# A change to a kernel

A Trainium2 kernel in raw Bass. Each change is traced through the code before it is run; then its result is given, and at the end why.

## The inputs

From the reference program:

~~~python
D_MODEL = 2048
BATCH = 1
SEQ = 256
DEPTH = 1
CHUNK = 64
N_MIXERS = 4
CONV_KERNEL = 31
LN_EPS = 1e-5
RWKV_HEAD_DIM = 64
RWKV_HEADS = D_MODEL // RWKV_HEAD_DIM
DECAY_LORA = 96
AAA_LORA = 96
GATE_LORA = 256
GN_EPS = 64e-5
SHORT_KERNEL = 3
FOX_HEAD_DIM = 128
FOX_HEADS = D_MODEL // FOX_HEAD_DIM
Q_BLOCK = 128
D_FF = 4 * D_MODEL
RMS_EPS = 1e-6
D_MIX = D_MODEL
D_POOL = D_MIX // 2
POOL_WINDOWS = (2, 4, 8, 16)
N_POOL_GROUPS = len(POOL_WINDOWS)
POOL_GROUP = D_POOL // N_POOL_GROUPS
D_ATTN = D_MIX - D_POOL
N_HEADS = 8
HEAD_DIM = D_ATTN // N_HEADS
IDX_HEADS = 16
IDX_DIM = 64
INDEXER_SCALE = (IDX_HEADS * IDX_DIM) ** -0.5
MAX_TOPK = 256
N_BUCKETS = 32
MAX_DISTANCE = 128
PEER_HEADS = 8
PEER_KEYS = 128
N_EXPERTS = PEER_KEYS * PEER_KEYS
PEER_QDIM = 256
PEER_HALF = PEER_QDIM // 2
PEER_TOPK = 16
PEER_CHUNK = 128
ALPHA = (2 * DEPTH) ** 0.25
BETA = (8 * DEPTH) ** -0.25
NEG_INF = -1e30
D_IN = sum(SPLIT_SIZES)
_drawn_inputs = setup_inputs
def setup_inputs(seed=0):
    out = dict(first_inputs(seed))
    for name, value in second_inputs(seed + 1).items():
        if name != "x":
            out[name + "_2"] = value
    return out
def setup_inputs(seed=0):
    import zlib
    import numpy as np
    out = dict(_drawn_inputs(seed))
    spreads = {}
    factors = {'norm1_g': 3.041,
     'cc_b_in': 3.117,
     'cc_ln_g': 2.944,
     'cc_ln_b': 3.298,
     'ln2_b_2': 2.79,
     'norm2_g': 3.358,
     'cc_dw_b': 3.354,
     'cc_b_out': 3.996}
    for name, (base, spread) in spreads.items():
        noise = np.random.default_rng([zlib.crc32(name.encode()), seed]).standard_normal(out[name].shape)
        drawn = base * np.exp(spread * noise) if base else spread * noise
        out[name] = __import__('jax').numpy.asarray(drawn.astype(out[name].dtype))
    for name, factor in factors.items():
        out[name] = (out[name] * factor).astype(out[name].dtype)
    return out
~~~

## The kernel

This version passes the check below. Parts that the changes do not touch are left out, as marked.

~~~python
from contextlib import ExitStack
import concourse.bass as bass
from concourse import mybir
F32 = mybir.dt.float32
F32R = mybir.dt.float32r
U32 = mybir.dt.uint32
ACT = mybir.ActivationFunctionType
ALU = mybir.AluOpType
AX = mybir.AxisListType.X
P = 128
TOK = 256
NT = TOK // P
D = 2048
# ... lines 14 to 21 left out
ALPHA = 2 ** 0.25
# ... lines 23 to 31 left out
PEER_HEADS = 8
PEER_TOPK = 16
KEYS = 128
SLOTS = PEER_HEADS * PEER_TOPK
RING = 8
DENSE = 1472
CUTS = (0, 512, 1024, DENSE)
PIECES = len(CUTS) - 1
EARLY = CUTS[2]
REST = D - DENSE
# ... lines 42 to 47 stand in the diff
C_ID, C_ONE, C_IOTA, C_CAUSAL, C_CNT, C_HOT, C_ALPHA, C_END = 0, 128, 256, 384, 896, 1920, 2304, 2432
V_N1, V_N2, V_FIN, V_BV, V_BG, V_DWB, V_LNG, V_LNB, V_BOUT, V_L1G, V_L1B, V_PSC, V_END = (
    0, 16, 32, 48, 64, 80, 96, 112, 128, 144, 160, 176, 184)
PROJ_ORDER = (8, 9, 0, 1, 4, 5, 2, 3, 6, 7)
CHOSEN = ((0, 0, 0), (1, 0, 0), (0, 0, 1), (1, 0, 1), (0, 1), (0, 2), (0, 3), (1, 1), (1, 2), (1, 3))
SCORED = ((0, 0, 0), (1, 0, 0), (0, 0, 1), (1, 0, 1), (0, 1), (1, 1), (0, 2), (1, 2), (0, 3), (1, 3))
def build(nc, a, out):
    with ExitStack() as ctx:
        def sem(name):
            return ctx.enter_context(nc.semaphore(name))
        def at(name, offset, shape, dtype=F32):
            return nc.alloc_sbuf_tensor_at(name, [shape[0], *shape[1:]], dtype, offset=offset)
        KB = 1024
        base = (nc.sbuf_base + 63) // 64 * 64
        o_x, o_t, o_ah, o_al = base, base + 16 * KB, base + 32 * KB, base + 48 * KB
        o_raw, o_hi, o_lo = base + 64 * KB, base + 96 * KB, base + 112 * KB
        o_z = base + 128 * KB
        o_c = o_z + 64 * KB
        X = at("X", o_x, [P, KT, TOK])
# ... lines 67 to 76 left out
        VT = at("VT", o, [P, V_END]); o += V_END * 4
# ... lines 78 to 84 left out
        ident = cst[:, C_ID:C_ID + P]
        ones = cst[:, C_ONE:C_ONE + P]
        alpha_id = cst[:, C_ALPHA:C_ALPHA + P]
# ... lines 88 to 123 left out
        hnat = at("hnat", o_z + 16 * KB, [P, NT, D])
# ... lines 125 to 136 left out
        bpos = at("bpos", o, [P, 32], U32); o += 128
        bij = at("bij", o, [P, 2, 32], U32); o += 256
        bijf = at("bijf", o, [P, 2, 32]); o += 256
        assert o <= o_z + 64 * KB
        o = o_c + C_CAUSAL * 4
        eid = at("eid", o, [P, NT, SLOTS], U32); o += KB
        gate = at("gate", o, [P, NT, SLOTS]); o += KB
        dots = at("dots", o, [P, NT, SLOTS]); o += KB
        gelu = at("gelu", o, [P, NT, SLOTS]); o += KB
        coef = at("coef", o, [P, NT, SLOTS]); o += KB
        eijs = at("eijs", o, [P, NT, 2, SLOTS]); o += 2 * KB
        gsum = at("gsum", o, [P, NT, PEER_HEADS]); o += 64
        ering = at("ering", o, [P, 2, RING], U32); o += 64
        vring = at("vring", o, [P, 4, 2], U32); o += 32
# ... lines 151 to 161 stand in the diff
        def row(t, j):
# ... lines 163 to 169 stand in the diff
        g_lo = at("g_lo", o_z + v_bytes, [P, 2, NT, P], F32R)
# ... lines 171 to 177 stand in the diff
        v_lo = at("v_lo", o_z + 34 * KB, [P, V_SLOTS, DENSE], F32R)
        assert 34 * KB + (V_SLOTS + 1) * v_bytes <= 64 * KB
        gb = at("gb", base, [P, 2, D])
        y = at("y", base + 16 * KB, [P, NT, D])
        mixed = at("mixed", base + 32 * KB, [P, NT, D])
        def psum(name):
            return ctx.enter_context(nc.psum_tensor(name, [P, 512], F32))
        bank = [psum(f"bank{m}") for m in range(4)]
        misc = [psum(f"misc{m}") for m in range(4)]
        x_banks = misc + bank[1:4] + bank[0:1]
# ... lines 188 to 202 left out
        conv_step, dve_step, diag_ok, taps_ps = sems("conv_step", "dve_step", "diag_ok", "taps_ps")
        rsq_ok, hidh_ok, hid_ok = sems("rsq_ok", "hidh_ok", "hid_ok")
        NORMS = ("rms1", "lnc", "rms2", "rms3", "ln1")
        n_mean, n_meansb, n_cent, n_sq, n_var, n_eps, n_root, n_out, n_hi, n_op = (
# ... lines 207 to 215 left out
            "v_ps", "v_ok", "lg_ps", "lg_ok", "cen_ok", "exp_ok", "prob_ok")
        pT_ps, pT_ok, att_ps, att_hi, att_lo = sems("pT_ps", "pT_ok", "att_ps", "att_hi", "att_lo")
        subk_in, subT_ps, subT_ok, hn_ps, hn_ok = sems("subk_in", "subT_ps", "subT_ok", "hn_ps", "hn_ok")
        key_ps, key_ok, gcen_ok, gexp_ok, eid_ok = sems(
            "key_ps", "key_ok", "gcen_ok", "gexp_ok", "eid_ok")
        row_in = sems(*[f"row_in{j}" for j in range(RING)])
        row_used, ering_ok, gelu_ok, coef_ok = sems("row_used", "ering_ok", "gelu_ok", "coef_ok")
        keyT_ps, keyT_ok, coefT_ps, coefT_ok, oh_ok, quad_ps, mat_ok = sems(
# ... lines 224 to 229 stand in the diff
        gb_in, var_ok, rt_ok, y_ok, y_out = sems("gb_in", "var_ok", "rt_ok", "y_ok", "y_out")
        class Steps:
            def __init__(self, engine, semaphore):
                self.engine, self.semaphore, self.count = engine, semaphore, 0
            def __call__(self, instruction, hold=True):
                instruction.then_inc(self.semaphore, 1)
                self.count += 1
                if hold:
# ... lines 238 to 252 left out
        def _(sp):
# ... lines 254 to 258 left out
            def chunk(c, view, g, G):
                sp.wait_ge(lo_done, G * SUBS + (2 * c + 2 - SUBS))
                sp.dma_start(raw[:, c, :, :], view[bass.ds(g, 1), :, 4 * c:4 * c + 4, :]
                             .rearrange("o p k n -> (o p) k n")).then_inc(raw_in[c], 16)
            sp.dma_start(cst[:, 0:C_CAUSAL], a["table"][:, 0:C_CAUSAL]).then_inc(consts_in, 16)
# ... lines 264 to 269 left out
            sp.dma_start(cst[:, C_CAUSAL:C_END], a["table"][:, C_CAUSAL:C_END]).then_inc(cst2_in, 16)
            with sp.Fori(1, G_OUT) as g:
                for c in range(4):
                    sp.wait_ge(lo_done, g * SUBS + (2 * c + 2 - SUBS))
# ... lines 274 to 286 left out
            with sp.Fori(0, 4) as g:
# ... lines 288 to 291 left out
            for g in range(1, 4):
                G = G_QRY + g
                for c in range(4):
                    if c < 3:
                        sp.wait_ge(sub_used, (G - 1) * 7 + (2 * c + 2))
                    else:
                        sp.wait_ge(bank_done[3], G)
                    sp.dma_start(raw[:, c, :, :], w_qr[g, :, 4 * c:4 * c + 4, :]).then_inc(raw_in[c], 16)
# ... lines 300 to 307 stand in the diff
                    sp.wait_ge(piece_used, 12 * r + (3 * slot - 3))
                    value_rows(V_SLOTS * r + slot, slot)
            sp.wait_ge(glo_ok, KEYS)
            for i, name in enumerate(("ln2_g", "ln2_b")):
                sp.dma_start(gb[:, i, :], a[name].broadcast_to([P, D])).then_inc(gb_in, 16)
            for t in range(NT):
                for half in range(2):
                    cols = slice(half * D // 2, (half + 1) * D // 2)
                    sp.wait_ge(y_ok, 2 * t + half + 1)
                    sp.dma_start(out[0, t * P:(t + 1) * P, cols], y[:, t, cols]).then_inc(y_out, 16)
            sp.wait_ge(y_out, 2 * 16 * NT)
        @block.gpsimd
        def _(pool):
            def low_weights(first, end):
# ... lines 322 to 342 left out
            def gather(table, t, first, n):
                with pool.Fori(0, n // (2 * RING)) as r:
                    for half in range(2):
                        nc.gpsimd.tensor_copy(ering[:, half, :],
                                              eid[:, t, bass.ds((2 * r + half) * RING + first % SLOTS, RING)]
                                              ).then_inc(ering_ok, 1)
                        pool.wait_ge(ering_ok, 2 * r + (half + 1 + first // RING))
                        for j in range(RING):
                            pool.wait_ge(row_used, (2 * r + half) * RING + (first + j + 1))
                            pool.sem_inc(passed, 1)
                            pool.indirect_dma_start(row(t, j), None, table,
                                                    bass.IndirectOffsetOnAxis(ering[:, half, j:j + 1], 0)
                                                    ).then_inc(row_in[j], 16)
            for t in range(NT):
                pool.wait_ge(bank_done[3], G_END if t else G_QRY)
# ... lines 358 to 366 stand in the diff
                    pool.wait_ge(row_used, N * RING + (j + 1))
                    pool.sem_inc(passed, 1)
                nc.gpsimd.tensor_copy(vring[:, u, :],
                                      eid[:, t, bass.ds((Q - t * (SLOTS // RING)) * RING + 2 * u, 2)]
                                      ).then_inc(vring_ok, 1)
                pool.wait_ge(vring_ok, 4 * Q + (u + 1))
                pool.sem_inc(passed, 1)
                for j in (2 * u, 2 * u + 1):
# ... lines 375 to 382 stand in the diff
            half = SLOTS // RING
            for t in range(NT):
                with pool.Fori(1 if t == 0 else half, half * (t + 1)) as Q:
                    for u in range(4):
                        value_gathers(Q, u, t)
        @block.tensor
        def _(pe):
            def group(hi, lo, G, ready, base, step, order, hooks, both=None):
                for s in range(SUBS):
                    if s in hooks:
                        hooks[s]()
                    pe.wait_ge(ready, base + step * (s + 1))
# ... lines 395 to 423 left out
            for m in range(4):
                pe.sem_inc(bank_free[m], 1)
# ... lines 426 to 615 left out
                nc.tensor.matmul(misc[0][:, 0:TOK], ones, mix_sum[:], start=True, stop=True).then_inc(n_mean["ln1"], 1)
# ... lines 617 to 657 left out
            def second_head():
                pe.wait_ge(bank_free[3], G_QRY + 2)
                pe.wait_ge(hn_ok, 8)
                for t in range(NT):
                    score(misc[2 + t], t, 2, 2)
            def key_scores(g):
                def work():
                    pe.wait_ge(bank_free[3], G_QRY + g + 2)
                    if g != 2:
                        pe.wait_ge(key_ok, SCORED.index((1, g - 2) if g == 3 else (1, 0, 1)) + 1)
# ... lines 668 to 670 left out
            def first_queries(m):
                pe.wait_ge(bank_free[m], G_QRY + 1)
                for k in range(KT):
                    pe.wait_ge(n_out["ln1"], 2 * (k // 2) + 2)
# ... lines 675 to 680 left out
            def queries(G, hooks):
                for s in range(SUBS):
                    if s in hooks:
                        hooks[s]()
                    pe.wait_ge(n_out["ln1"], 2 * s + 2)
# ... lines 686 to 703 left out
            pe.wait_ge(key_ok, SCORED.index((1, 0, 0)) + 1)
# ... lines 705 to 708 left out
            for g in range(2, 4):
                queries(G_QRY + g, {2: key_scores(g - 1)})
            key_scores(3)()
            pe.sem_inc(quad_ps, 2)
            pe.sem_inc(piece_used, 2 * PIECES)
            def turn_keys(t):
                pe.wait_ge(eid_ok, CHOSEN.index((t, 3)) + 1)
                for k in range(2):
# ... lines 717 to 756 stand in the diff
                    pe.wait_ge(vlo_ok, 4 * R + (u + 1))
                    for c in range(PIECES):
                        cols = slice(CUTS[c], CUTS[c + 1])
                        vh, vl = v_hi[u % 2][:, cols], v_lo[:, u, cols]
                        for t in range(NT):
                            dst = acc[t][c][:, 0:CUTS[c + 1] - CUTS[c]]
                            gh, gl = g_hi[:, u % 2, t, :], g_lo[:, u % 2, t, :]
                            nc.tensor.matmul(dst, gh, vh, start=False, stop=False)
# ... lines 765 to 767 left out
            with pe.Fori(0, KEYS // 4 - 1) as R:
                value_products(R)
            value_products(KEYS // 4 - 1, final=True)
        @block.scalar
        def _(act):
            def round_sub(G, s, raw_count):
# ... lines 774 to 781 left out
                nc.scalar.copy(w_hi[:, s % 4], raw[:, s // 2, 2 * (s % 2):2 * (s % 2) + 2, :]).then_inc(hi_done, 1)
# ... lines 783 to 792 left out
            def squares(n, src, first, end):
                nc.scalar.activation(T[:, first:end, :], src[:, first:end, :], ACT.Square).then_inc(n_sq[n], 1)
            def first_mean(n, ps, out):
                act.wait_ge(n_mean[n], 1)
                nc.scalar.mul(out, ps, TO_MEAN).then_inc(n_meansb[n], 1)
            def rest_of_mean(n, ps, pair):
                act.wait_ge(n_mean[n], 2)
                nc.scalar.mul(pair[:, 0, :], ps, -1.0).then_inc(n_meansb[n], 1)
# ... lines 801 to 804 left out
            def rms_tiles(n, g, base):
                for m in range(4):
                    k = 4 * g + m
                    act.wait_ge(n_out[n], k + 1)
                    nc.scalar.copy(A_hi[:, k, :], T[:, k, :]).then_inc(n_hi[n], 1)
                    if base + k >= 4:
                        act.wait_ge(ssq_ok, base + k - 3)
# ... lines 812 to 815 left out
            for name, col in VEC:
                v = a[name].rearrange("(r c) -> r c", c=P) if name == "final_g" else a[name][0].rearrange("(r c) -> r c", c=P)
                act.dma_start(vrow[col % P:col % P + v.shape[0], col // P, :], v).then_inc(
# ... lines 819 to 843 left out
            def tap_diagonals(g, taps):
                for i in range(2):
                    for j in taps:
                        nc.scalar.activation(diag[:, i, j, :], ident, ACT.Copy,
                                             scale=dwT[:, bass.ds(2 * g + i, 1), j:j + 1].rearrange("p o j -> p (o j)")
# ... lines 849 to 898 left out
            for c, (first, end) in enumerate(CHUNKS):
                act.wait_ge(n_out["lnc"], c + 1)
                for k in range(first, end):
                    nc.scalar.activation(T[:, k, :], Z[:, k, :], ACT.Silu, bias=VT[:, V_LNB + k:V_LNB + k + 1],
                                         scale=VT[:, V_LNG + k:V_LNG + k + 1]).then_inc(silu_ok, 1)
# ... lines 904 to 1009 left out
            for p in range(2):
                act.wait_ge(pm_ok, 4 * p + 4)
                nc.scalar.copy(A_hi[:, 4 * p:4 * p + 4, :], proj[:, 4 * p:4 * p + 4, :]).then_inc(pm_hi, 1)
# ... lines 1013 to 1021 left out
            for s in range(3, SUBS):
# ... lines 1023 to 1025 left out
                if s > 4:
                    act.wait_ge(n_cent["ln1"], s - 4)
# ... lines 1028 to 1033 left out
            def query_out(g, m):
                act.wait_ge(bank_done[m], G_QRY + g + 1)
                nc.scalar.copy(qh[:, 4 * g + m, :], bank[m][:, 0:TOK]).then_inc(bank_free[m], 1)
# ... lines 1037 to 1039 left out
            def head_scores(h):
                for t in range(NT):
                    act.wait_ge(key_ps, SCORED.index((t, 0, h)) + 1)
                    scores(misc[2 * h + t], t, 2 * h, 2)
            def group_scores(g):
                for t in range(NT):
                    act.wait_ge(key_ps, SCORED.index((t, g)) + 1)
                    scores(misc[2 * (g % 2) + t], t, 4 * g, 4)
            def tokens_out(first):
                for r in range(first, first + 4):
                    act.wait_ge(hn_ps, r + 1)
                    nc.scalar.copy(hnat[:, r // 4, 512 * (r % 4):512 * (r % 4) + 512], misc[r % 4][:]).then_inc(hn_ok, 1)
# ... lines 1052 to 1054 left out
            nc.scalar.copy(subT[:], misc[3][:, 0:2 * P].rearrange("p (i k) -> p i k", i=2)).then_inc(subT_ok, 1)
            head_scores(0)
            query_out(0, 2)
            tokens_out(0)
            query_out(0, 3)
            tokens_out(4)
            head_scores(1)
            for g in range(1, 4):
                if g > 1:
                    group_scores(g - 1)
# ... lines 1065 to 1072 stand in the diff
                    for i in range(4):
                        nc.scalar.activation(hot[:, h, k, i, :], cst[:, C_IOTA:C_IOTA + KEYS], ACT.Abs,
                                             bias=neg_key[:, k, bass.ds(first + i, 1)]).then_inc(oh_ok, 1)
                act.wait_ge(oh_ok, 13 * q + 8)
                act.sem_inc(passed, 1)
                nc.scalar.activation(hot[:, h], hot[:, h], ACT.Relu, bias=cst[:, C_IOTA + 1:C_IOTA + 2], scale=-2.0
                                     ).then_inc(oh_ok, 1)
                act.wait_ge(oh_ok, 13 * q + 9)
# ... lines 1081 to 1097 stand in the diff
            def value_high(R, u, cols):
                if cols.start == 0:
                    act.wait_ge(part_in[u], 16 * R + 32)
                    act.wait_ge(piece_used, 12 * R + (3 * u + 2))
# ... lines 1102 to 1141 stand in the diff
                    weights_high(R, u)
                    value_high(R, u, late)
            load_table(ACT.Sqrt, 5)
            act.wait_ge(piece_used, 2 * PIECES + KEYS * PIECES)
            act.wait_ge(glo_ok, KEYS)
            act.wait_ge(row_used, (NT + 2) * (SLOTS // RING) * RING + RING)
            acc = ((bank[0], bank[1], misc[0]), (bank[2], bank[3], misc[1]))
            for t in range(NT):
                for c in range(PIECES):
                    nc.scalar.copy(mixed[:, t, CUTS[c]:CUTS[c + 1]], acc[t][c][:, 0:CUTS[c + 1] - CUTS[c]]
                                   ).then_inc(mixed_ok, 1)
                nc.scalar.copy(mixed[:, t, DENSE:D], rest[:, t, :]).then_inc(mixed_ok, 1)
# ... lines 1154 to 1157 left out
        def _(dve):
# ... lines 1159 to 1162 left out
            def normalise(n, src, sums, pair, scaled, low):
                def less_rest(c):
                    first, end = CHUNKS[c]
# ... lines 1166 to 1188 left out
            def low_part(n, c, src, hi, lo):
                first, end = CHUNKS[c]
                dve.wait_ge(n_hi[n], c + 1)
                V.tensor_tensor(lo[:, first:end, :], src[:, first:end, :], hi[:, first:end, :].bitcast(F32), ALU.subtract
                                ).then_inc(n_op[n], (end - first) // 2)
            def rms_tiles(n, g, gain, base):
# ... lines 1195 to 1198 left out
                for m in range(4):
                    k = 4 * g + m
                    dve.wait_ge(n_hi[n], k + 1)
                    V.tensor_tensor(A_lo[:, k, :], T[:, k, :], A_hi[:, k, :].bitcast(F32), ALU.subtract
                                    ).then_inc(n_op[n], 1)
# ... lines 1204 to 1213 left out
            for c in range(4):
                dve.wait_ge(part_in[c], 16)
                x1 = xnat[:, 1, 512 * c:512 * c + 512]
# ... lines 1217 to 1286 left out
            def conv_scaled(c):
                first, end = CHUNKS[c]
# ... lines 1289 to 1362 left out
            def keep_best(b):
                nk = P * (b + 1)
                dve.wait_ge(idx_acc, IDX_HEADS * (NT - b))
                src = score
                for _ in range(TOPK // 8):
                    step(V.max(top8[:], src[:, 0:nk]))
                    step(V.match_replace(work[:, 0:nk], top8[:], src[:, 0:nk], TAKEN))
                    src = work
# ... lines 1371 to 1389 left out
            for g, w in enumerate(WINDOWS):
                v = proj[:, 2 * g:2 * g + 2, :]
                src, d = 0, 1
                step(V.tensor_copy(pbuf[:, 0, :, 16:16 + TOK], v))
                while d < w:
                    step(V.tensor_tensor(pbuf[:, 1 - src, :, 16:16 + TOK], pbuf[:, src, :, 16:16 + TOK],
                                         pbuf[:, src, :, 16 - d:16 - d + TOK], ALU.add))
                    src, d = 1 - src, 2 * d
# ... lines 1398 to 1475 left out
            for m in range(4):
# ... lines 1477 to 1479 left out
                V.tensor_tensor(xk, bank[m][:, 0:TOK], xk, ALU.add).then_inc(bank_free[m], 1)
            def mix_scaled(c):
                first, end = CHUNKS[c]
                step(V.tensor_tensor(X[:, first:end, :], X[:, first:end, :], over_tiles(rstd[:], end - first), ALU.mult))
                for k in range(first, end):
                    V.tensor_scalar(X[:, k, :], X[:, k, :], VT[:, V_L1G + k:V_L1G + k + 1],
                                    VT[:, V_L1B + k:V_L1B + k + 1], ALU.mult, ALU.add).then_inc(n_out["ln1"], 1)
# ... lines 1487 to 1497 left out
            def choose(t, g, *head):
                dve.wait_ge(key_ok, SCORED.index((t, g, *head)) + 1)
# ... lines 1500 to 1521 left out
                mine = slice(16 * first, 16 * (first + n))
# ... lines 1523 to 1525 left out
                V.tensor_copy(eid[:, t, mine], eidf[:, 0:16 * n]).then_inc(eid_ok, 1)
# ... lines 1527 to 1529 left out
            def gates(t):
                g3 = gate[:, t, :].rearrange("p (h k) -> p h k", k=16)
                dve.wait_ge(gexp_ok, t + 1)
                step(V.tensor_reduce(gsum[:, t, :], g3, AX, ALU.add))
                step(V.reciprocal(gsum[:, t, :], gsum[:, t, :]))
                step(V.tensor_tensor(g3, g3, gsum[:, t, :].unsqueeze(2).broadcast_to([P, PEER_HEADS, 16]), ALU.mult))
            rounds = SLOTS // RING
            def expert_dots(t, first, n):
                for r in range(first, first + n):
                    N = r + t * rounds
                    for j in range(RING):
                        dve.wait_ge(row_in[j], 16 * N + 16)
                        V.tensor_tensor_reduce(out=row(t, j), in0=row(t, j), in1=hnat[:, t, :], scale=1.0,
                                               scalar=0.0, op0=ALU.mult, op1=ALU.add,
# ... lines 1544 to 1549 stand in the diff
                    dve.wait_ge(quad_ps, q + 1)
                    V.tensor_tensor(hot[:, h, 1], iota.unsqueeze(1).broadcast_to([P, 4, KEYS]),
                                    keyT[:, 1, bass.ds(8 * r + 4 * h, 4)].unsqueeze(2)
                                    .broadcast_to([P, 4, KEYS]), ALU.is_equal).then_inc(oh_ok, 1)
                    for i in range(4):
                        V.tensor_scalar(hot[:, h, 0, i, :], iota,
# ... lines 1556 to 1572 stand in the diff
                for j in (2 * u, 2 * u + 1):
                    dve.wait_ge(row_in[j], 16 * N + 16)
                    dve.wait_ge(row_used, N * RING + (RING + j))
                    V.scalar_tensor_tensor(rest[:, t, :], vrows[:, j, :],
                                           coef[:, t, bass.ds((R - t * rounds) * RING + j, 1)],
                                           rest[:, t, :], ALU.mult, ALU.add).then_inc(row_used, 1)
            choose(0, 0, 0)
            choose(1, 0, 0)
            choose(0, 0, 1)
            dve.wait_ge(hn_ok, 8)
            expert_dots(0, 0, 1)
            choose(1, 0, 1)
            expert_dots(0, 1, 1)
            choose(0, 1)
            expert_dots(0, 2, 2)
            choose(0, 2)
            expert_dots(0, 4, 3)
            choose(0, 3)
            dve.sem_inc(gcen_ok, 1)
            expert_dots(0, 7, 5)
            choose(1, 1)
# ... lines 1594 to 1617 stand in the diff
                weights_low(0, u)
# ... lines 1619 to 1624 stand in the diff
                        value_low(R, u)
                        gathered(R, t, u)
            dve.wait_ge(gb_in, 32)
            def norm_stats(t):
                f = fstat[:, t, :]
                for c in range(4):
                    dve.wait_ge(mixed_ok, 4 * t + min(c + 1 + c // 2, 4))
                    step(V.bn_stats(bn[:, t, c, :], mixed[:, t, 512 * c:512 * c + 512]), hold=c == 3)
# ... lines 1633 to 1636 left out
            for t in range(NT):
# ... lines 1638 to 1640 left out
                for half in range(2):
# ... lines 1642 to 1644 left out
                    V.scalar_tensor_tensor(y[:, t, cols], y[:, t, cols], f[:, 4:5], gb[:, 1, cols],
                                           ALU.mult, ALU.add).then_inc(y_ok, 1)
# ... lines 1647 to 1689 left out
~~~

## The check

Each version is built for the chip and then run in the instruction-level simulator with its race detector on. The run must end, and the outputs must be finite and agree with the reference within bounds. A version can fail by a data race, a semaphore race, a deadlock, NaN or inf, wrong values, a read of memory that it has not written, or a refusal by the build. The simulator fills memory that was never written with NaN and refuses most reads of bytes that still belong to an earlier tile.

## Change 1, to the kernel above

~~~diff
--- before.py
+++ after.py
@@ -42,6 +42,15 @@
 V_SLOTS = 4
 G_IN, G_OUT, G_MLP, G_PROJ, G_MIX, G_QRY, G_END = 0, 8, 12, 44, 54, 58, 62
 SUBS = 8
+PARTS = 4
+PART = TOK // 2 // PARTS
+HALF = SLOTS // 2
+SHARE = HALF // PARTS
+PART_ROWS = ("s0 s1 s2 s3 r0 r1 r2 r3 " * 2
+             + "s0 s1 s2 s3 x1 x2 r2 r3 " * 2
+             + "s0 s1 s2 s3 x1 x2 x3 s0 s1 s2 s3 x1 x2 x3 x4 s0 "
+             + "s1 s2 s3 x1 x2 x3 x4 s0 s1 s2 s3 x1 x3 x4 s0 s1").split()
+EARLY_STEPS = TOK // 2 // 4 + 2 * PART // 4
 SHIFT_TILES = 12
 TO_MEAN = -KT / SHIFT_TILES
 CHUNKS = ((0, 2), (2, 4), (4, 8), (8, 12), (12, 16))
@@ -151,11 +160,20 @@
         bn = at("bn", o, [P, NT, 4, 6]); o += 192
         fstat = at("fstat", o, [P, NT, 8]); o += 64
         assert o <= o_c + C_ALPHA * 4
-        o = o_c + C_END * 4 + V_END * 4
+        o = o_c + C_END * 4
+        pick = at("pick", o, [P, PARTS, P]); o += 2 * KB
         keyT = at("keyT", o, [P, 2, P]); o += KB
         coefT = at("coefT", o, [P, NT, P]); o += KB
-        eidf = at("eidf", o, [P, 32]); o += 128
         neg_key = at("neg_key", o, [P, 2, P]); o += KB
+        member = at("member", o, [P, PARTS]); o += 64
+        stack = at("stack", o, [P, PART]); o += 128
+        eid_half = at("eid_half", o, [P, HALF]); o += 256
+        eidf = eid_half[:, 0:32]
+        part_eid = at("part_eid", o, [P, HALF], U32); o += 256
+        part_gate = at("part_gate", o_z + 16 * KB - 1536, [P, PARTS, PARTS, SHARE])
+        part_coef = at("part_coef", o_z + 16 * KB - 512, [P, SLOTS])
+        hpart = (at("hpart0", o_z + 32 * KB, [P, D]), at("hpart1", o_z + 48 * KB, [P, D]))
+        assert o <= o_c + C_END * 4 + V_END * 4 + 5 * KB
         rows_split = at("rows_split", o_hi, [P, RING // 2, D])
         rows_act = at("rows_act", o_ah, [P, RING // 2, D])
         rows_raw = at("rows_raw", o_raw, [P, RING // 2, D])
@@ -163,7 +181,12 @@
             if j < RING // 2:
                 return rows_split[:, j, :]
             return (rows_raw if t else rows_act)[:, j - RING // 2, :]
-        wmat = at("wmat", base, [P, NT, KEYS, P])
+        part_row = {**{f"s{j}": rows_split[:, j, :] for j in range(4)}, **{f"r{j}": rows_raw[:, j, :] for j in range(4)},
+                    "x1": at("row_x1", o_z + 40 * KB, [P, D])[:], "x2": at("row_x2", o_z + 56 * KB, [P, D])[:],
+                    "x3": at("row_x3", o_z + 16 * KB, [P, D])[:], "x4": at("row_x4", o_z + 24 * KB, [P, D])[:]}
+        def last_use(name):
+            return TOK // 2 + HALF + max(n for n, used in enumerate(PART_ROWS) if used == name)
+        wmat = at("wmat", base, [P, NT * PARTS, KEYS, PART])
         hot = at("hot", o_z, [P, 2, 2, 4, KEYS])
         v_bytes = DENSE * 4
         v_hi = (at("v_hi0", o_z + 34 * KB + V_SLOTS * v_bytes, [P, DENSE], F32R), at("v_hi1", o_z, [P, DENSE], F32R))
@@ -171,7 +194,7 @@
         assert v_bytes + 2 * KB <= 8 * KB
         rest = at("rest", o_z + 8 * KB, [P, NT, REST])
         g_hi = at("g_hi", o_z + 8 * KB + NT * REST * 4, [P, 2, NT, P], F32R)
-        assert 8 * KB + NT * REST * 4 + 2 * KB <= 16 * KB
+        assert 8 * KB + NT * REST * 4 + 2 * KB <= 16 * KB - 1536
         vrows = at("vrows", o_z + 16 * KB, [P, RING, REST])
         assert RING * REST * 4 <= 18 * KB
         v_raw = at("v_raw", o_z + 34 * KB, [P, V_SLOTS, DENSE])
@@ -224,6 +247,7 @@
             "keyT_ps", "keyT_ok", "coefT_ps", "coefT_ok", "oh_ok", "quad_ps", "mat_ok")
         key_neg_ok = sem("key_neg_ok")
         zsum_ok = sem("zsum_ok")
+        half_ok, half_ps = n_hi["ln1"], n_op["ln1"]
         vhi_ok, vlo_ok, ghi_ok, glo_ok, piece_used, vring_ok = sems(
             "vhi_ok", "vlo_ok", "ghi_ok", "glo_ok", "piece_used", "vring_ok")
         alpha_ps, rest_ok, mixed_ok = sems("alpha_ps", "rest_ok", "mixed_ok")
@@ -300,8 +324,10 @@
             def value_rows(i, slot):
                 sp.dma_start(v_raw[:, slot], w_v[bass.ds(i, 1)].rearrange("o p n -> (o p) n")
                              ).then_inc(part_in[slot], 16)
-            sp.wait_ge(gcen_ok, NT)
-            for i in range(V_SLOTS):
+            sp.wait_ge(row_used, RING + TOK // 2 + HALF + 3 * SHARE)
+            value_rows(0, 0)
+            sp.wait_ge(row_used, RING + NT * SLOTS)
+            for i in range(1, V_SLOTS):
                 value_rows(i, i)
             with sp.Fori(1, KEYS // V_SLOTS) as r:
                 for slot in range(V_SLOTS):
@@ -358,9 +384,26 @@
                 for h in range(2):
                     pool.wait_ge(eid_ok, CHOSEN.index((t, 0, h)) + 1)
                     gather(a["peer_u"][0], t, t * SLOTS + h * SLOTS // 8, SLOTS // 8)
-                for g in range(1, 4):
+                for g in range(1, 2 if t else 4):
                     pool.wait_ge(eid_ok, CHOSEN.index((t, g)) + 1)
                     gather(a["peer_u"][0], t, t * SLOTS + g * SLOTS // 4, SLOTS // 4)
+            pool.wait_ge(eid_ok, len(CHOSEN) + 1)
+            for n, name in enumerate(PART_ROWS):
+                N = SLOTS + HALF + n
+                half = N // RING % 2
+                if n % RING == 0:
+                    nc.gpsimd.tensor_copy(ering[:, half, :], part_eid[:, n:n + RING]).then_inc(ering_ok, 1)
+                    pool.wait_ge(ering_ok, N // RING + 1)
+                if name == "x3":
+                    pool.wait_ge(alpha_ps, 1)
+                    pool.wait_ge(rest_ok, 1)
+                if name == "x4":
+                    pool.wait_ge(alpha_ps, 2)
+                before = [m for m in range(n) if PART_ROWS[m] == name]
+                pool.wait_ge(row_used, RING + max([N - RING] + [SLOTS + HALF + m for m in before]) + 1)
+                pool.indirect_dma_start(part_row[name], None, a["peer_u"][0],
+                                        bass.IndirectOffsetOnAxis(ering[:, half, n % RING:n % RING + 1], 0)
+                                        ).then_inc(row_in[n % RING], 16)
             def value_gathers(Q, u, t):
                 N = Q + NT * SLOTS // RING
                 for j in (2 * u, 2 * u + 1):
@@ -375,8 +418,7 @@
                     pool.indirect_dma_start(vrows[:, j, :], None, a["peer_v"][0],
                                             bass.IndirectOffsetOnAxis(vring[:, u, j % 2:j % 2 + 1], 0),
                                             element_offset=DENSE).then_inc(row_in[j], 16)
-            pool.wait_ge(alpha_ps, 1)
-            pool.wait_ge(rest_ok, 1)
+            pool.wait_ge(row_used, RING + NT * SLOTS)
             for u in range(4):
                 value_gathers(0, u, 0)
             pool.wait_ge(mat_ok, 2 + 2 * SLOTS // 4)
@@ -717,40 +759,74 @@
                     last = nc.tensor.transpose(misc[t][:, k * P:(k + 1) * P], eijs[:, t, k, :], ident)
                 last.then_inc(keyT_ps, 1)
             acc = ((bank[0], bank[1], misc[0]), (bank[2], bank[3], misc[1]))
-            def turn_weights(t):
-                pe.wait_ge(coef_ok, t + 1)
-                if t:
-                    pe.wait_ge(mat_ok, 2 + 32 * t)
-                nc.tensor.transpose(misc[2][:, 0:P], coef[:, t, :], ident).then_inc(coefT_ps, 1)
-            def quads(t):
-                with pe.Fori(0, SLOTS // RING) as r:
+            def turn_weights():
+                pe.wait_ge(coef_ok, 1)
+                nc.tensor.transpose(misc[2][:, 0:P], coef[:, 0, :], ident).then_inc(coefT_ps, 1)
+            def alpha_tokens(t):
+                for c in range(PIECES):
+                    last = nc.tensor.matmul(acc[t][c][:, 0:CUTS[c + 1] - CUTS[c]], alpha_id,
+                                            hnat[:, t, CUTS[c]:CUTS[c + 1]], start=True, stop=False)
+                last.then_inc(alpha_ps, 1)
+            def part_tokens(q):
+                for c in range(4):
+                    pe.wait_ge(hn_ok, 9 + max(4 * q + c - 1, 0))
+                    nc.tensor.matmul(bank[2 + c % 2][:], pick[:, q, :], hnat[:, 1, 512 * c:512 * c + 512],
+                                     start=True, stop=True).then_inc(hn_ps, 1)
+            def to_parts(src, at_col, n):
+                pe.wait_ge(half_ok, n)
+                for q in range(PARTS):
+                    last = nc.tensor.matmul(bank[3][:, at_col + q * HALF:at_col + (q + 1) * HALF], pick[:, q, :], src,
+                                            start=True, stop=True)
+                last.then_inc(half_ps, 1)
+            def part_weights(q):
+                pe.wait_ge(coef_ok, 3 + q)
+                pe.wait_ge(mat_ok, 2 + min(TOK // 2 // 4 + q * PART // 4, EARLY_STEPS))
+                if q == PARTS - 1:
+                    pe.wait_ge(coefT_ok, 1 + q)
+                nc.tensor.matmul(misc[2][:, 0:PART], coef[:, 1, :], ident[:, q * PART:(q + 1) * PART], start=True, stop=False)
+                nc.tensor.matmul(misc[2][:, 0:PART], part_coef[:], stack[:], start=False, stop=True).then_inc(coefT_ps, 1)
+            def quads(first, rounds):
+                with pe.Fori(first, first + rounds) as r:
                     for h in range(2):
-                        q = 2 * r + (h + 32 * t)
-                        if t == 0:
+                        q = 2 * r + h
+                        if 2 * first < EARLY_STEPS:
                             pe.wait_ge(oh_ok, 13 * q + 13)
                         else:
-                            pe.wait_ge(oh_ok, 5 * q + (8 * 32 + 5))
+                            pe.wait_ge(oh_ok, 5 * q + (8 * EARLY_STEPS + 5))
                         pe.wait_ge(mat_ok, q + 1)
                         for i in range(4):
                             last = nc.tensor.matmul(misc[2 + h][:, i * P:(i + 1) * P], hot[:, h, 1, i, :],
                                                     hot[:, h, 0, i, :], start=True, stop=True)
                         last.then_inc(quad_ps, 1)
-            turn_keys(0)
-            turn_weights(0)
-            quads(0)
-            turn_keys(1)
-            pe.wait_ge(keyT_ok, 1)
-            pe.wait_ge(key_neg_ok, 1)
-            pe.wait_ge(hn_ok, 8)
             for m in range(4):
                 pe.wait_ge(bank_free[m], G_END + 1)
-            for t in range(NT):
-                for c in range(PIECES):
-                    last = nc.tensor.matmul(acc[t][c][:, 0:CUTS[c + 1] - CUTS[c]], alpha_id,
-                                            hnat[:, t, CUTS[c]:CUTS[c + 1]], start=True, stop=False)
-            last.then_inc(alpha_ps, 1)
-            turn_weights(1)
-            quads(1)
+            turn_keys(0)
+            part_tokens(0)
+            pe.wait_ge(key_neg_ok, 1)
+            alpha_tokens(0)
+            turn_weights()
+            quads(0, 8)
+            pe.wait_ge(hn_ok, 13)
+            to_parts(eid_half[:], 0, 1)
+            quads(8, 8)
+            to_parts(gate[:, 1, HALF:SLOTS], 256, 2)
+            turn_keys(1)
+            pe.wait_ge(half_ok, 3)
+            part_tokens(1)
+            for q in range(2):
+                part_weights(q)
+                part_tokens(2 + q)
+                if q:
+                    pe.wait_ge(keyT_ok, 1)
+                    pe.wait_ge(hn_ok, 9 + 4 * PARTS)
+                    alpha_tokens(1)
+                quads(16 + 4 * q, 4)
+            part_weights(2)
+            part_weights(3)
+            quads(24, 8)
+            pe.wait_ge(coefT_ok, 1 + PARTS)
+            pe.wait_ge(mat_ok, 2 + 2 * SLOTS // 4)
+            nc.tensor.transpose(misc[3][:, 0:P], coefT[:, 1, :], ident).then_inc(coefT_ps, 1)
             def value_products(R, final=False):
                 for u in range(4):
                     pe.wait_ge(glo_ok, 4 * R + (u + 1))
@@ -1065,8 +1141,8 @@
                 for m in range(4):
                     query_out(g, m)
             group_scores(3)
-            def hot_quad(r, h):
-                q, first = 2 * r + h, 8 * r + 4 * h
+            def hot_quad(t, r, h):
+                q, first = 2 * r + (h + 32 * t), 8 * r + 4 * h
                 act.wait_ge(quad_ps, q + 1)
                 act.sem_inc(passed, 1)
                 for k in range(2):
@@ -1081,17 +1157,37 @@
                 act.sem_inc(passed, 1)
                 for i in range(4):
                     nc.scalar.activation(hot[:, h, 0, i, :], hot[:, h, 0, i, :], ACT.Copy,
-                                         scale=coefT[:, 0, bass.ds(first + i, 1)]).then_inc(oh_ok, 1)
-            def weights_out(t, r, h):
-                act.wait_ge(quad_ps, 2 * r + (h + 32 * t + 3))
+                                         scale=coefT[:, t, bass.ds(first + i, 1)]).then_inc(oh_ok, 1)
+            def weights_out(t, q, r, h):
+                act.wait_ge(quad_ps, 2 * r + (h + 8 * q + 32 * t + 3))
                 act.sem_inc(passed, 1)
-                nc.scalar.copy(wmat[:, t, :, bass.ds(8 * r + 4 * h, 4)].rearrange("p i n -> p n i"),
+                nc.scalar.copy(wmat[:, t * PARTS + q, :, bass.ds(8 * r + 4 * h, 4)].rearrange("p i n -> p n i"),
                                misc[2 + h][:].rearrange("p (n i) -> p n i", n=4)).then_inc(mat_ok, 1)
-            def weigh(t):
-                act.wait_ge(row_used, RING + SLOTS * (t + 1))
-                nc.scalar.activation(gelu[:, t, :], dots[:, t, :], ACT.Gelu).then_inc(gelu_ok, 1)
-                act.wait_ge(coefT_ps, t + 1)
-                nc.scalar.copy(coefT[:, t, :], misc[2][:, 0:P]).then_inc(coefT_ok, 1)
+            def part_quads(t, q, more):
+                with act.Fori(0, 4 if more else 3) as r:
+                    for h in range(2):
+                        weights_out(t, q, r, h)
+                        hot_quad(t, r + (4 * q + 1), h)
+                if not more:
+                    for h in range(2):
+                        weights_out(t, q, 3, h)
+            def weigh(t, n, first, end):
+                act.wait_ge(row_used, RING + SLOTS * t + end)
+                nc.scalar.activation(gelu[:, t, first:end], dots[:, t, first:end], ACT.Gelu).then_inc(gelu_ok, 1)
+            def part_weigh(q):
+                weigh(1, q, HALF + q * SHARE, HALF + (q + 1) * SHARE)
+                act.wait_ge(coefT_ps, 2 + q)
+                nc.scalar.copy(coefT[:, 1, q * PART:(q + 1) * PART], misc[2][:, 0:PART]).then_inc(coefT_ok, 1)
+            def part_tokens_out(q):
+                for c in range(4):
+                    act.wait_ge(hn_ps, 8 + 4 * q + c + 1)
+                    nc.scalar.copy(hpart[q % 2][:, 512 * c:512 * c + 512], bank[2 + c % 2][:]).then_inc(hn_ok, 1)
+            def keys_out(t):
+                act.wait_ge(keyT_ps, t + 1)
+                nc.scalar.mul(neg_key[:], misc[t][:, 0:2 * P].rearrange("p (s n) -> p s n", s=2), -1.0).then_inc(key_neg_ok, 1)
+                if t:
+                    nc.scalar.copy(keyT[:], misc[t][:, 0:2 * P].rearrange("p (s n) -> p s n", s=2)).then_inc(keyT_ok, 1)
+                act.wait_ge(key_neg_ok, t + 1)
             def soft(t):
                 act.wait_ge(gcen_ok, t + 1)
                 nc.scalar.activation(gate[:, t, :], gate[:, t, :], ACT.Exp).then_inc(gexp_ok, 1)
@@ -1102,40 +1198,55 @@
                 nc.scalar.copy(v_hi[u % 2][:, cols], v_raw[:, u, cols]).then_inc(vhi_ok, 1)
             def weights_high(R, u):
                 act.wait_ge(piece_used, 12 * R + (3 * u + 3))
-                nc.scalar.copy(g_hi[:, u % 2], wmat[:, :, bass.ds(4 * R + u, 1), :]
-                               .rearrange("p t o n -> p t (o n)")).then_inc(ghi_ok, 1)
+                nc.scalar.copy(g_hi[:, u % 2].rearrange("p t (q n) -> p (t q) n", q=PARTS),
+                               wmat[:, :, bass.ds(4 * R + u, 1), :].rearrange("p t o n -> p t (o n)")).then_inc(ghi_ok, 1)
+            act.wait_ge(eid_ok, CHOSEN.index((0, 3)) + 1)
+            nc.scalar.copy(pick[:].rearrange("p q (b n) -> p q b n", b=PARTS), ident.rearrange("p (q n) -> p q n", q=PARTS)
+                           .unsqueeze(2).broadcast_to([P, PARTS, PARTS, PART])).then_inc(hn_ok, 1)
+            part_tokens_out(0)
             soft(0)
-            act.wait_ge(keyT_ps, 1)
-            nc.scalar.mul(neg_key[:], misc[0][:, 0:2 * P].rearrange("p (s n) -> p s n", s=2), -1.0).then_inc(key_neg_ok, 1)
-            weigh(0)
+            keys_out(0)
+            weigh(0, 0, 0, SLOTS)
+            act.wait_ge(coefT_ps, 1)
+            nc.scalar.copy(coefT[:, 0, :], misc[2][:, 0:P]).then_inc(coefT_ok, 1)
             act.sem_inc(mat_ok, 2)
-            act.wait_ge(key_neg_ok, 1)
             act.wait_ge(coefT_ok, 1)
             for h in range(2):
-                hot_quad(0, h)
-            with act.Fori(0, SLOTS // RING - 1) as r:
-                for h in range(2):
-                    weights_out(0, r, h)
-                    hot_quad(r + 1, h)
-            for h in range(2):
-                weights_out(0, SLOTS // RING - 1, h)
+                hot_quad(0, 0, h)
+            for q in range(3):
+                part_quads(0, q, True)
             soft(1)
             load_table(ACT.Gelu, 4)
-            act.wait_ge(keyT_ps, 2)
-            nc.scalar.copy(keyT[:], misc[1][:, 0:2 * P].rearrange("p (s n) -> p s n", s=2)).then_inc(keyT_ok, 1)
+            part_quads(0, 3, False)
+            keys_out(1)
+            weigh(1, 0, 0, HALF)
+            act.wait_ge(eid_ok, len(CHOSEN))
+            part_tokens_out(1)
+            for q in range(2):
+                part_weigh(q)
+                part_tokens_out(2 + q)
+                act.wait_ge(coefT_ok, 2 + q)
+                for h in range(2):
+                    hot_quad(1, 4 * q, h)
+                part_quads(1, q, False)
+            part_weigh(2)
             early, late = slice(0, EARLY), slice(EARLY, DENSE)
+            act.wait_ge(row_used, RING + last_use("x2") + 1)
             value_high(0, 0, early)
             value_high(0, 0, late)
-            weigh(1)
-            with act.Fori(0, SLOTS // RING) as r:
-                for h in range(2):
-                    weights_out(1, r, h)
+            part_weigh(3)
+            for q in range(2, 4):
+                with act.Fori(0, 4) as r:
+                    for h in range(2):
+                        weights_out(1, q, r, h)
             act.wait_ge(mat_ok, 2 + 2 * SLOTS // 4)
             weights_high(0, 0)
             for u in range(1, 4):
                 value_high(0, u, early)
                 weights_high(0, u)
                 value_high(0, u, late)
+            act.wait_ge(coefT_ps, 2 + PARTS)
+            nc.scalar.copy(coef[:, 1, :], misc[3][:, 0:P]).then_inc(coefT_ok, 1)
             with act.Fori(1, KEYS // 4) as R:
                 for u in range(4):
                     value_high(R, u, early)
@@ -1544,6 +1655,37 @@
                                                accum_out=dots[:, t, r * RING + j:r * RING + j + 1]
                                                ).then_inc(row_used, 1)
             iota = cst[:, C_IOTA:C_IOTA + KEYS]
+            def part_dots(q, first, n):
+                dve.wait_ge(hn_ok, 9 + 4 * (q + 1))
+                for i in range(q * SHARE + first, q * SHARE + first + n):
+                    N = SLOTS + HALF + i
+                    dve.wait_ge(row_in[i % RING], 16 * (N // RING) + 16)
+                    V.tensor_tensor_reduce(out=part_row[PART_ROWS[i]], in0=part_row[PART_ROWS[i]], in1=hpart[q % 2][:],
+                                           scale=1.0, scalar=0.0, op0=ALU.mult, op1=ALU.add,
+                                           accum_out=dots[:, 1, HALF + i:HALF + i + 1]).then_inc(row_used, 1)
+            def membership():
+                step(V.tensor_reduce(member[:], ident.rearrange("p (b n) -> p b n", b=PARTS), AX, ALU.add), hold=False)
+                step(V.tensor_reduce(stack[:], ident.rearrange("p (b n) -> p n b", b=PARTS), AX, ALU.add), hold=False)
+                step(V.memset(coef[:, 1, HALF:SLOTS], 0.0), hold=False)
+                step(V.memset(part_coef[:], 0.0))
+                V.tensor_scalar(rest[:], hnat[:, :, DENSE:D], ALPHA, None, ALU.mult).then_inc(rest_ok, 1)
+            def experts_to_parts():
+                step(V.scalar_tensor_tensor(eid_half[:], eijs[:, 1, 0, HALF:SLOTS], float(KEYS), eijs[:, 1, 1, HALF:SLOTS],
+                                            ALU.mult, ALU.add))
+                dve.sem_inc(half_ok, 1)
+            def of_members(col):
+                return V.tensor_tensor(part_gate[:], bank[3][:, col:col + 256].rearrange("p (q b s) -> p q b s", q=PARTS, b=PARTS),
+                                       member[:].unsqueeze(1).unsqueeze(3).broadcast_to([P, PARTS, PARTS, SHARE]), ALU.mult)
+            def experts_in_parts():
+                dve.wait_ge(half_ps, 1)
+                step(of_members(0))
+                step(V.tensor_reduce(eid_half[:].rearrange("p (q s) -> p q s", q=PARTS),
+                                     part_gate[:].rearrange("p q b s -> p q s b"), AX, ALU.add))
+                V.tensor_copy(part_eid[:], eid_half[:]).then_inc(eid_ok, 1)
+            def gates_in_parts():
+                dve.wait_ge(half_ps, 2)
+                step(of_members(256))
+                dve.sem_inc(half_ok, 1)
             def one_hots(r):
                 for h in range(2):
                     q = 2 * r + (h + 32)
@@ -1556,17 +1698,24 @@
                                         keyT[:, 0, bass.ds(8 * r + (4 * h + i), 1)],
                                         coefT[:, 1, bass.ds(8 * r + (4 * h + i), 1)],
                                         ALU.is_equal, ALU.mult).then_inc(oh_ok, 1)
-            def coefficients(t):
+            def coefficients(t, n):
                 dve.wait_ge(gelu_ok, t + 1)
-                V.tensor_tensor(coef[:, t, :], gelu[:, t, :], gate[:, t, :], ALU.mult).then_inc(coef_ok, 1)
+                V.tensor_tensor(coef[:, t, 0:n], gelu[:, t, 0:n], gate[:, t, 0:n], ALU.mult).then_inc(coef_ok, 1)
+            def part_coefficients(q):
+                dve.wait_ge(gelu_ok, 3 + q)
+                dve.wait_ge(coefT_ps, 1 + q)
+                mine = slice(HALF + q * SHARE, HALF + (q + 1) * SHARE)
+                V.tensor_tensor(part_coef[:, HALF:SLOTS].rearrange("p (b s) -> p b s", b=PARTS), part_gate[:, q],
+                                gelu[:, 1, mine].unsqueeze(1).broadcast_to([P, PARTS, SHARE]), ALU.mult).then_inc(coef_ok, 1)
             def value_low(R, u):
                 dve.wait_ge(vhi_ok, 8 * R + (2 * u + 2))
                 V.tensor_tensor(v_lo[:, u], v_raw[:, u], v_hi[u % 2][:].bitcast(F32),
                                 ALU.subtract).then_inc(vlo_ok, 1)
             def weights_low(R, u):
                 dve.wait_ge(ghi_ok, 4 * R + (u + 1))
-                V.tensor_tensor(g_lo[:, u % 2], wmat[:, :, bass.ds(4 * R + u, 1), :]
-                                .rearrange("p t o n -> p t (o n)"), g_hi[:, u % 2].bitcast(F32),
+                V.tensor_tensor(g_lo[:, u % 2].rearrange("p t (q n) -> p (t q) n", q=PARTS),
+                                wmat[:, :, bass.ds(4 * R + u, 1), :].rearrange("p t o n -> p t (o n)"),
+                                g_hi[:, u % 2].bitcast(F32).rearrange("p t (q n) -> p (t q) n", q=PARTS),
                                 ALU.subtract).then_inc(glo_ok, 1)
             def gathered(R, t, u):
                 N = R + NT * rounds
@@ -1594,24 +1743,34 @@
             expert_dots(0, 12, 4)
             gates(0)
             expert_dots(1, 0, 1)
-            coefficients(0)
+            coefficients(0, SLOTS)
             expert_dots(1, 1, 1)
             choose(1, 2)
-            expert_dots(1, 2, 6)
+            expert_dots(1, 2, 2)
             choose(1, 3)
             dve.sem_inc(gcen_ok, 1)
-            expert_dots(1, 8, 6)
+            experts_to_parts()
+            membership()
+            expert_dots(1, 4, 1)
+            experts_in_parts()
+            expert_dots(1, 5, 2)
             gates(1)
-            expert_dots(1, 14, 2)
-            value_low(0, 0)
-            coefficients(1)
-            V.tensor_scalar(rest[:], hnat[:, :, DENSE:D], ALPHA, None, ALU.mult).then_inc(rest_ok, 1)
+            dve.sem_inc(half_ok, 1)
+            expert_dots(1, 7, 1)
+            for q in range(PARTS):
+                part_dots(q, 0, SHARE)
+                if q == 0:
+                    coefficients(1, HALF)
+                    gates_in_parts()
+                if q == PARTS - 1:
+                    value_low(0, 0)
+                part_coefficients(q)
             dve.wait_ge(keyT_ok, 1)
-            dve.wait_ge(coefT_ok, NT)
-            with dve.Fori(0, rounds) as r:
+            dve.wait_ge(coefT_ok, 1 + PARTS)
+            with dve.Fori(EARLY_STEPS // 2 - 16, 16) as r:
                 one_hots(r)
             dve.wait_ge(rest_ok, 1)
-            dve.wait_ge(coef_ok, NT)
+            dve.wait_ge(coef_ok, 2 + PARTS)
             weights_low(0, 0)
             gathered(0, 0, 0)
             for u in range(1, 4):
@@ -1619,6 +1778,7 @@
                 value_low(0, u)
                 gathered(0, 0, u)
             for t in range(NT):
+                dve.wait_ge(coefT_ok, 1 + (PARTS + 1) * t)
                 with dve.Fori(t * rounds if t else 1, (t + 1) * rounds) as R:
                     for u in range(4):
                         weights_low(R, u)
~~~

### Trace

Step 1. Hunks in order.
- Constants: PART=32, HALF=64, SHARE=16, PART_ROWS, EARLY_STEPS=32+16=48.
- SBUF: `pick` over VT; `member`, `stack`, `eid_half`, `part_eid`, `part_gate`, `part_coef`, `hpart`, rows x1 to x4; `wmat` as [P, 8, KEYS, 32].
- Semaphores: `half_ok, half_ps` alias `n_hi["ln1"], n_op["ln1"]`.
- SP: value row 0 waits on row_used at 3 shares; rows 1 to 3 wait on all dots.
- Pool: tile 1 gathers 64 slots normally, then 64 named rows.
- PE: `part_tokens`, `to_parts` (banks 2, 3), `part_weights` (misc[2]), split quads, a transpose back (misc[3]).
- ACT: hot quads up to step 47, partial gelus, `hpart` copies.
- DVE: `part_dots`, membership, masked gates, `one_hots` from step 48.

Step 2. Space. After C_END: 2048+1024+1024+1024+64+128+256+256 = 5824 bytes, against 736+5120 = 5856. In o_z: `g_hi` ends at 8192+4608+2048 = 14848, exactly 16384-1536. `part_gate` takes 1024 bytes to 15872, `part_coef` 512 to 16384. `wmat` is 8*128*32*4 = 128 KiB. All fit.

Step 3. Is the rearranged arithmetic right? `pick[p,q,b*32+n]` is ident[p,q*32+n], so partition (b,n) gets token 32q+n. `member[p,b]` marks block b, so the reduced `eid_half[q*16+s]` is the expert of slot 64+16b+s. The dot lands in dots[:,1,64+16q+s]. `part_coef` is masked by member, and `stack` sums partitions with equal p%32, giving row 64+16b+s, column n. The lower 64 rows come from `coef[:,1,:]` times 32 identity columns; its upper half is memset to 0 and the lower half of `part_coef` too. The two matmuls form one group, start then stop. Correct.

Step 4. Are there 64 named rows? 16+16+16+16 = 64. Tile 1's ordinary rounds on DVE: 1+1+2+1+2+1 = 8, 64 rows. Pool gathers 16+16+32 = 64. Total row_used is 8+128+64+64 = 264, which is `RING + NT * SLOTS`.

Step 5. Row reuse. n=0: N=192, ering_ok wait 25 after 24 increments; the half is 0, continuing the parity. The wait is row_used >= 193, so row 184 is used. At n=39, s0 was last n=32: the wait is 8+224+1 = 233, that dot finished. Each row_in[j] has one transfer in flight, because N-8 is always in the max. An index half is rewritten at N only after row_used reached N, so row N-9 is used and the half is idle.

Step 6. Do x3 and x4 overwrite live tokens? x3 is `hnat[:,0]`; `alpha_ps` 1 and `rest_ok` 1 guard it. x4 is `hnat[:,1]`; `alpha_ps` 2 comes from `alpha_tokens(1)`, after `part_tokens(3)` in PE order. Ordinary dots on tile 1 finished long before through row_used. x1 and x2 wait for eid_ok 11, after all choices.

Step 7. `hpart`. Copy 2 overwrites hpart0 after `part_weigh(0)` waited on the 16 dots of part 0; copy 3 after those of part 1. DVE waits on hn_ok 13, 17, 21, 25: 8 old, 1 for pick, 4 each. SP's slot 0 is 34816 to 40704: inside hpart0, below x1 at 40960; it waits for 48 part dots, so hpart0's last reader is past. v_hi0 starts at 58368, inside x2 only; ACT waits for x2's last use, n=52. vrows and slots 1 to 3 wait for all 264.

Step 8. Does `wmat` hit live rows? (1,0) covers r0, r1, last used n=12, 13, stored after 16 dots. (1,1) covers r2, r3, last n=30, 31, stored after 32. (1,2) and (1,3) cover s0 to s3, stored after `part_weigh(3)`. Tile 0's parts lie on rows_act, after weigh(0). The order holds.

Step 9. PSUM. part_tokens q=0: waits 9, 9, 10, 11; q=1: 12, 13, 14, 15, so each bank was copied out before reuse. `to_parts` at column 0 waits hn_ok 13. At column 256 it waits half_ok 2, after DVE's held read of columns 0 to 255. Could `part_tokens(1)` collide with `gates_in_parts` on bank 3? `pe.wait_ge(half_ok, 3)` precedes it, and the increment follows a held step. `alpha_tokens(1)` waits hn_ok 25 and keyT_ok 1. alpha_tokens(0) opens misc[0] after key_neg_ok 1, and turn_keys(1) uses misc[1] only. The Trainium skill (PSUM page) says start clears bits bank-wide per quadrant; nothing starts a new group in an accumulator bank after its alpha matmul.

Step 10. misc[2]: part_weights waits mat_ok 34, 42, 50, 50; the fourth also coefT_ok 4, so part 2's result is copied. quads at 48 wait oh_ok 5*48+389 = 629 = 624+5, and DVE starts only after coefT_ok 5. The last transpose waits coefT_ok 5 and mat_ok 66; it is coefT_ps number 1+4+1 = 6, which ACT awaits. DVE awaits coefT_ok 6 before tile 1's values. `hot` hands over from ACT to DVE at q=48 through quad_ps 49: step 46 has been read.

Step 11. Can it deadlock? PE stops after step 15 for half_ok 1, which DVE gives after choose(1,3), with no need of later PE steps; coefficients(0) needs only weigh(0). DVE then awaits half_ps 1, given. gates(1) needs soft(1), which ACT reaches after steps to 23; PE is in quads(8,8). turn_keys(1) precedes the half_ok 3 wait, so keys_out(1), weigh(1) and coefficients(1) proceed. Pool at n=46 needs alpha_ps 2, which needs only part 1's dots and copy 3. ACT's wait for n=52 needs DVE past part_coefficients(2), whose gelu came earlier. value_low(0,0) needs that value_high. No cycle appears.

Step 12. Same-engine hazards. `member`, `stack` and both memsets are covered by the held last memset. `part_coef` rewriting waits coefT_ps 1+q. `eid_half` is rewritten only after half_ps 1. The ring index copy is awaited by ering_ok.

Step 13. Left open. Any earlier use of `n_hi["ln1"]` and `n_op["ln1"]` would be in omitted lines; printed `mix_scaled` signals by n_out and `queries` waits on it. The tenants of o_z+32K to 40K while choose(1,1) onward runs are omitted, as are those after VT; hpart1 waits for all ten choices and hpart0 only for seven, consistent with a dead tenant under hpart0. No fault can be rested on these.

Step 14. No printed line yields a fault. The riskiest new access is x4 over `hnat[:,1]`, closed by `pool.wait_ge(alpha_ps, 2)`; after it the early hpart0 write, whose old tenant is unseen. The forecast is that the version passes.

Verdict before the run: it passes the check (chance of passing: 83 in 100).

### Result

The version passed the check. It also gave the right result on a Trainium2 chip.

## Why change 1 passed

A near version failed with a data race:

~~~text
RaceCondition: Single-core race (core 0)
READ(member_131) without proper synchronization with prior op WRITE(member_131) which is DVE instruction #2018, but this READ is only synchronized with DVE instructions through #2017.
Prior Instruction I-14994 : DVE TensorReduce out=[dt.float32@member_131_set:[[4, 128], [1, 4]]] in=[dt.float32@cst_55_set:[[2432, 128], [32, 4], [1, 32]]] op=AluOpType.add axis=AxisListType.X  update:S[dve_step]++1
[cut]
~~~

From that version to this one:

~~~diff
--- before.py
+++ after.py
@@ -1666,7 +1666,7 @@
             def membership():
                 step(V.tensor_reduce(member[:], ident.rearrange("p (b n) -> p b n", b=PARTS), AX, ALU.add), hold=False)
-                V.tensor_reduce(stack[:], ident.rearrange("p (b n) -> p n b", b=PARTS), AX, ALU.add)
-                V.memset(coef[:, 1, HALF:SLOTS], 0.0)
-                V.memset(part_coef[:], 0.0)
+                step(V.tensor_reduce(stack[:], ident.rearrange("p (b n) -> p n b", b=PARTS), AX, ALU.add), hold=False)
+                step(V.memset(coef[:, 1, HALF:SLOTS], 0.0), hold=False)
+                step(V.memset(part_coef[:], 0.0))
                 V.tensor_scalar(rest[:], hnat[:, :, DENSE:D], ALPHA, None, ALU.mult).then_inc(rest_ok, 1)
             def experts_to_parts():
~~~

The version holds because the one-time tables built on the Vector engine are finished before that engine reads them back. `of_members` reads `member` in `experts_in_parts`, and `membership` writes it. In between, `expert_dots(1, 4, 1)` and `dve.wait_ge(half_ps, 1)` wait on other semaphores.

In the near version the `member` reduce was `step(..., hold=False)`: it raised `dve_step`, but `stack` and both memsets were issued without `step`. No held step then stood between that write and the read. The message says so: `member_131` was written by DVE instruction #2018 (I-14994, `update:S[dve_step]++1`), and the read was synchronised only through #2017. Instruction #2017 is likely the held step in `experts_to_parts`.

Here all four go through `step`, and the last, `step(V.memset(part_coef[:], 0.0))`, keeps the default hold. Its wait, whose body after `if hold:` is left out, takes in the count of all four. An increment alone orders nothing; a later wait that reaches it does. That rule comes from the message. The Trainium skill's VectorE page agrees: the DRAIN does not make a same-engine read-after-write safe. The near version on a chip: not run.

The trace in hindsight. The forecast was right. Step 12 decided it, "covered by the held last memset", though it did not name `of_members` as the reader.

Step 8 says "Tile 0's parts lie on rows_act". Each part takes 16 KiB, and `rows_act` starts at base + 32 KiB, so only parts 2 and 3 do.

Step 11 says `alpha_ps` 2 "needs only part 1's dots and copy 3". On the tensor queue it also follows `part_weights(1)` with mat_ok 42, `keyT_ok` 1 and the quads of part 0; still no cycle.

The other counts stand. Step 12 rested on the omitted hold body. Step 13 left open any earlier use of the aliased semaphores and the old tenants under `hpart` and after VT; the pass, and the right result on the chip, show no fault there in those runs.

To carry over. When a change adds a small table written and later read on the Vector engine, find the wait or explicit drain between them that covers the write; `hold=False` is safe only if a later held step, another such wait or an explicit drain comes before the read.
